# A change to a kernel

A Trainium2 kernel in Tile for eight cores. Each change is traced through the code before it is run; then its result is given, and at the end why.

## The reference

~~~python
import math
import jax, jax.numpy as jnp
from jax import lax
import numpy as np
D_MODEL = 2048
BATCH = 1
SEQ = 512
DEPTH = 1
N_META = 16
BLOCK_Q = 128
SB_HEADS = 8
SB_HEAD_DIM = 128
SB_WIDTH = SB_HEADS * SB_HEAD_DIM
DIFF_HEADS = 8
DIFF_QK_DIM = 64
DIFF_V_DIM = 2 * DIFF_QK_DIM
DIFF_QK_WIDTH = DIFF_HEADS * 2 * DIFF_QK_DIM
DIFF_WIDTH = DIFF_HEADS * DIFF_V_DIM
MIX_WIDTH = SB_WIDTH + DIFF_WIDTH
IN_SIZES = (SB_WIDTH, SB_WIDTH, SB_WIDTH, SB_WIDTH,
            DIFF_QK_WIDTH, DIFF_QK_WIDTH, DIFF_WIDTH, DIFF_WIDTH)
IN_WIDTH = 4 * SB_WIDTH + 2 * DIFF_QK_WIDTH + 2 * DIFF_WIDTH
ROPE_THETA = 500000.0
ROT_DIM = DIFF_QK_DIM // 4
RMS_EPS = 1e-6
SUBLN_EPS = 1e-5
kernel_name = "hybrid_stickbreak_diffattn_layer"
def rms_norm(x, w, eps=RMS_EPS):
    xf = x.astype(jnp.float32)
    y = xf * lax.rsqrt(jnp.mean(xf * xf, axis=-1, keepdims=True) + eps)
    return (y * w.astype(jnp.float32)).astype(x.dtype)
def lambda_init_for(layer):
    return 0.8 - 0.6 * math.exp(-0.3 * layer)
def partial_rope(x, cos, sin):
    half = ROT_DIM // 2
    c = cos[None, :, None, None, :]
    s = sin[None, :, None, None, :]
    x1 = x[..., :half]
    x2 = x[..., half:ROT_DIM]
    return jnp.concatenate([x1 * c - x2 * s, x2 * c + x1 * s, x[..., ROT_DIM:]], axis=-1)
def stick_breaking_block(q, k, v, q_pos, k_pos):
    z = jnp.einsum('bhqd,bhkd->bhqk', q, k) / math.sqrt(q.shape[-1])
    mask = k_pos[None, :] < q_pos[:, None]
    log_beta = jax.nn.log_sigmoid(z)
    log_keep = jnp.where(mask, jax.nn.log_sigmoid(-z), 0.0)
    tail = lax.cumsum(log_keep, axis=3, reverse=True) - log_keep
    a = jnp.where(mask, jnp.exp(log_beta + tail), 0.0)
    return jnp.einsum('bhqk,bhkd->bhqd', a, v)
def diff_attention_block(q, k, v, lam, q_pos, k_pos):
    s = jnp.einsum('bhcqd,bhckd->bhcqk', q, k) / math.sqrt(q.shape[-1])
    mask = k_pos[None, :] <= q_pos[:, None]
    p = jax.nn.softmax(jnp.where(mask, s, -jnp.inf), axis=-1)
    w = p[:, :, 0] - lam * p[:, :, 1]
    return jnp.einsum('bhqk,bhkd->bhqd', w, v)
def setup_float32(seed: int = 0) -> dict:
    key = jax.random.key(0)
    ks = jax.random.split(key, 13)
    f32 = jnp.float32
    x = jax.random.normal(ks[0], (BATCH, SEQ, D_MODEL), f32)
    meta = jax.random.normal(ks[1], (N_META, D_MODEL), f32)
    norm_w = 1.0 + 0.02 * jax.random.normal(ks[2], (DEPTH, D_MODEL), f32)
    w_in = jax.random.normal(ks[3], (DEPTH, D_MODEL, IN_WIDTH), f32) * D_MODEL ** -0.5
    q_norm_w = 1.0 + 0.02 * jax.random.normal(ks[4], (DEPTH, DIFF_QK_DIM), f32)
    k_norm_w = 1.0 + 0.02 * jax.random.normal(ks[5], (DEPTH, DIFF_QK_DIM), f32)
    lambda_q1 = 0.1 * jax.random.normal(ks[6], (DEPTH, DIFF_QK_DIM), f32)
    lambda_k1 = 0.1 * jax.random.normal(ks[7], (DEPTH, DIFF_QK_DIM), f32)
    lambda_q2 = 0.1 * jax.random.normal(ks[8], (DEPTH, DIFF_QK_DIM), f32)
    lambda_k2 = 0.1 * jax.random.normal(ks[9], (DEPTH, DIFF_QK_DIM), f32)
    subln_w = 1.0 + 0.02 * jax.random.normal(ks[10], (DEPTH, DIFF_V_DIM), f32)
    w_out = jax.random.normal(ks[11], (DEPTH, MIX_WIDTH, D_MODEL), f32) * MIX_WIDTH ** -0.5
    return {"x": x, "meta": meta, "norm_w": norm_w, "w_in": w_in,
            "q_norm_w": q_norm_w, "k_norm_w": k_norm_w,
            "lambda_q1": lambda_q1, "lambda_k1": lambda_k1,
            "lambda_q2": lambda_q2, "lambda_k2": lambda_k2,
            "subln_w": subln_w, "w_out": w_out}
def reference_float32(x, meta, norm_w, w_in, q_norm_w, k_norm_w, lambda_q1, lambda_k1,
              lambda_q2, lambda_k2, subln_w, w_out):
    f32 = jnp.float32
    b, seq = x.shape[0], x.shape[1]
    h = jnp.concatenate(
        [jnp.broadcast_to(meta[None].astype(x.dtype), (b, N_META, D_MODEL)), x], axis=1)
    t_all = h.shape[1]
    pos = jnp.arange(t_all, dtype=f32)
    inv_freq = ROPE_THETA ** (-jnp.arange(0, ROT_DIM, 2, dtype=f32) / ROT_DIM)
    ang = pos[:, None] * inv_freq[None, :]
    cos, sin = jnp.cos(ang), jnp.sin(ang)
    split_at = list(np.cumsum(IN_SIZES)[:-1])
    real_blocks = [(N_META + i * BLOCK_Q, N_META + (i + 1) * BLOCK_Q)
                   for i in range(seq // BLOCK_Q)]
    for l in range(DEPTH):
        last = l == DEPTH - 1
        q_start = N_META if last else 0
        blocks = ([] if last else [(0, N_META)]) + real_blocks
        lam_init = lambda_init_for(l)
        u = rms_norm(h, norm_w[l])
        proj = jnp.einsum('btd,de->bte', u, w_in[l])
        sb_q, sb_k, sb_v, sb_g, df_q, df_k, df_v, df_g = jnp.split(proj, split_at, axis=-1)
        def heads(t, n, d):
            return t.reshape(b, t.shape[1], n, d).transpose(0, 2, 1, 3).astype(f32)
        sbq = heads(sb_q[:, q_start:], SB_HEADS, SB_HEAD_DIM)
        sbk = heads(sb_k, SB_HEADS, SB_HEAD_DIM)
        sbv = heads(sb_v, SB_HEADS, SB_HEAD_DIM)
        dq = df_q.reshape(b, t_all, DIFF_HEADS, 2, DIFF_QK_DIM).astype(f32)
        dk = df_k.reshape(b, t_all, DIFF_HEADS, 2, DIFF_QK_DIM).astype(f32)
        dq = partial_rope(rms_norm(dq, q_norm_w[l]), cos, sin).transpose(0, 2, 3, 1, 4)
        dk = partial_rope(rms_norm(dk, k_norm_w[l]), cos, sin).transpose(0, 2, 3, 1, 4)
        dq = dq[:, :, :, q_start:]
        dv = heads(df_v, DIFF_HEADS, DIFF_V_DIM)
        lam = (jnp.exp(jnp.sum(lambda_q1[l].astype(f32) * lambda_k1[l].astype(f32)))
               - jnp.exp(jnp.sum(lambda_q2[l].astype(f32) * lambda_k2[l].astype(f32)))
               + lam_init)
        sb_outs, df_outs = [], []
        for (a, e) in blocks:
            q_pos = jnp.arange(a, e)
            k_pos = jnp.arange(e)
            qa, qe = a - q_start, e - q_start
            sb_outs.append(stick_breaking_block(
                sbq[:, :, qa:qe], sbk[:, :, :e], sbv[:, :, :e], q_pos, k_pos))
            df_outs.append(diff_attention_block(
                dq[:, :, :, qa:qe], dk[:, :, :, :e], dv[:, :, :e], lam, q_pos, k_pos))
        t_q = t_all - q_start
        sb_o = jnp.concatenate(sb_outs, axis=2).transpose(0, 2, 1, 3).reshape(b, t_q, SB_WIDTH)
        df_o = jnp.concatenate(df_outs, axis=2).transpose(0, 2, 1, 3)
        df_o = (rms_norm(df_o, subln_w[l], SUBLN_EPS) * (1.0 - lam_init)).reshape(b, t_q, DIFF_WIDTH)
        mixed = jnp.concatenate(
            [sb_o * jax.nn.silu(sb_g[:, q_start:].astype(f32)),
             df_o * jax.nn.silu(df_g[:, q_start:].astype(f32))], axis=-1).astype(h.dtype)
        y = jnp.einsum('bte,ed->btd', mixed, w_out[l])
        h = jnp.concatenate([h[:, :q_start], h[:, q_start:] + y], axis=1)
    return h[:, N_META:]
_drawn_inputs = setup_float32
def setup_float32(seed=0):
    import zlib
    import numpy as np
    out = dict(_drawn_inputs(seed))
    spreads = {}
    factors = {'norm_w': 3.761,
     'q_norm_w': 8.0,
     'k_norm_w': 8.0,
     'lambda_q1': 6.971,
     'lambda_k2': 8.0,
     'subln_w': 22.897}
    for name, (base, spread) in spreads.items():
        noise = np.random.default_rng([zlib.crc32(name.encode()), seed]).standard_normal(out[name].shape)
        drawn = base * np.exp(spread * noise) if base else spread * noise
        out[name] = __import__('jax').numpy.asarray(drawn.astype(out[name].dtype))
    for name, factor in factors.items():
        out[name] = (out[name] * factor).astype(out[name].dtype)
    return out
def setup_inputs():
    return {k: jnp.asarray(v).astype(jnp.bfloat16) for k, v in setup_float32(0).items()}
def reference(**inputs):
    out = reference_float32(**{k: v.astype(jnp.float32) for k, v in inputs.items()})
    return jax.tree.map(lambda v: v.astype(jnp.bfloat16), out)
~~~

## The kernel

This version passes the check below.

~~~python
import math
import ml_dtypes
import numpy as np
from concourse import mybir
import concourse.bass as bass
from concourse.libnrt import PhysicalAddress, logical_to_physical_core_id, get_dma_mask_from_physical
AF = mybir.ActivationFunctionType
ALU = mybir.AluOpType
AX = mybir.AxisListType
BF = mybir.dt.bfloat16
FH = mybir.dt.float16
F32 = mybir.dt.float32
def input_shard_spec():
    eight = ("core_a", "core_b", "hbm")
    return {"w_out": (None, None, eight), "x": (None, None, eight), "meta": (None, eight), "norm_w": (None, eight)}
def _consts():
    pos = np.arange(528, dtype=np.float64)
    inv = 500000.0 ** (-np.arange(0, 16, 2, dtype=np.float64) / 16)
    ang = pos[:, None] * inv[None, :]
    c, s = np.cos(ang), np.sin(ang)
    row = np.concatenate([c, c, -s, s], axis=1)
    tab = np.zeros((128, 5, 32), np.float32)
    for b in range(4):
        tab[:, b] = row[16 + 128 * b:16 + 128 * (b + 1)]
    tab[112:, 4] = row[:16]
    ident = np.eye(128, dtype=np.float32)
    q = np.arange(128)[:, None]
    k = np.arange(128)[None, :]
    m_sb = np.where(k < q, 0.0, -1e30).astype(np.float32)
    m_df = np.where(k <= q, 0.0, -1e30).astype(np.float32)
    cst = np.concatenate([ident, m_sb, m_df], axis=1)
    return tab.reshape(128, 160), cst.astype(ml_dtypes.bfloat16)
def kernel(tc, ins, outs):
    nc = tc.nc
    x, meta, w, wo, out = ins["x"], ins["meta"], ins["w_in"], ins["w_out"], outs[0]
    tab_np, cst_np = _consts()
    tab_d = nc.inline_tensor(tab_np)
    cst_d = nc.inline_tensor(cst_np)
    lam_init = 0.8 - 0.6 * math.exp(0.0)
    SEGS = [(4, 5), (0, 1), (2, 6), (3, 7)]
    with tc.sbuf_pool(name="sbuf", bufs=1) as pool, tc.sbuf_pool(name="work", bufs=2) as wk, \
            tc.psum_pool(name="pst", bufs=2) as pst, tc.psum_pool(name="psa", bufs=3) as psa, \
            tc.psum_pool(name="pss", bufs=1) as pss, tc.psum_pool(name="psm", bufs=1) as psm:
        pid = nc.sync.partition_id()
        xs = pool.tile([128, 4, 256], BF, name="xs")
        wt = pool.tile([128, 16, 8, 128], BF, name="wt")
        mt = pool.tile([128, 256], BF, name="mt")
        cst = pool.tile([128, 384], BF, name="cst")
        ident, m_sb, m_df = (cst[:, i * 128:(i + 1) * 128] for i in range(3))
        idh = pool.tile([128, 128], FH, name="idh")
        tab = pool.tile([128, 5, 2, 16], F32, name="tab")
        nwb = pool.tile([128, 2], BF, name="nwb")
        wq = pool.tile([128, 2, 64], BF, name="wq")
        lv = pool.tile([128, 4, 64], BF, name="lv")
        sub = pool.tile([128, 1], BF, name="sub")
        subc = pool.tile([128, 1], F32, name="subc")
        Ss = [pool.tile([128, 17 + 128 * (b + 1)], F32, name=f"S{b}") for b in range(4)]
        wot = pool.tile([128, 16, 256], BF, name="wot")
        xv = x[0].rearrange("(b p) d -> p b d", p=128)
        wv = w[0].rearrange("(k p) (s c) -> p k s c", p=128, s=8)
        nc.sync.dma_start(out=xs[:], in_=xv)
        nc.scalar.dma_start(out=cst[:, 0:128], in_=cst_d[:, 0:128])
        nc.scalar.dma_start(out=nwb[:], in_=ins["norm_w"][0].rearrange("(j p) -> p j", p=128))
        nc.vector.memset(mt[:], 0.0)
        nc.scalar.dma_start(out=mt[112:128, :], in_=meta[:, :])
        def load_w(p, j):
            for g in SEGS[p]:
                nc.sync.dma_start(out=wt[:, j::2, g, :], in_=wv[:, j::2, g, bass.ds(pid * 128, 128)])
        def hold_w(p, j):
            for g in SEGS[p]:
                nc.gpsimd.memset(wt[0:1, j, g, 0:1], 0.0)
        mhalf = pool.tile([128, 8], F32, name="mhalf")
        one = pool.tile([128, 1], F32, name="one")
        half = pool.tile([128, 1], F32, name="half")
        nwT = pool.tile([128, 2], F32, name="nwT")
        xTm = pool.tile([128, 8, 32], FH, name="xTm")
        xm = [[pool.tile([128, 256], FH, name=f"xm{j}{h}") for h in range(2)] for j in range(2)]
        xmm = pool.tile([128, 2, 16], FH, name="xmm")
        xTp = [[pool.tile([128, 8, 256], FH, name=f"xTp{j}{h}") for h in range(2)] for j in range(2)]
        ssp = pool.tile([128, 5], F32, name="ssp")
        ssa = pool.tile([128, 8, 5], F32, name="ssa")
        mraw = pool.tile([128, 4, 128], FH, name="mraw")
        aws = [pool.tile([128, 240 + 128 * b + 16], BF, name=f"aw{b}") for b in range(4)]
        wws = [pool.tile([128, 240 + 128 * b + 16], BF, name=f"ww{b}") for b in range(4)]
        yall = [pool.tile([128, 8, 256], BF, name=f"yall{b}") for b in range(4)]
        qk = [pool.tile([128, 5, 128], FH, name=f"qk{b}") for b in range(5)]
        qkS = [pool.tile([128, 2, 128], FH, name=f"qkS{b}") for b in range(5)]
        qkD = [pool.tile([128, 3, 128], FH, name=f"qkD{b}") for b in range(5)]
        raw = [pool.tile([128, 256], FH, name=f"raw{b}") for b in range(5)]
        rw = [pool.tile([128, 256], FH, name=f"rw{b}") for b in range(5)]
        wqk = pool.tile([128, 4, 64], BF, name="wqk")
        m4 = pool.tile([128, 8], F32, name="m4")
        m4e = pool.tile([128, 8], F32, name="m4e")
        vv = [pool.tile([128, 2, 128], BF, name=f"vv{b}") for b in range(5)]
        gss = [pool.tile([128, 4], F32, name=f"gss{b}") for b in range(5)]
        gse = [pool.tile([128, 4], F32, name=f"gse{b}") for b in range(5)]
        rst = [pool.tile([128, 4], F32, name=f"rst{b}") for b in range(5)]
        rr = pool.tile([128, 8], F32, name="rr")
        ms = pool.tile([128, 8], F32, name="ms")
        sst = pool.tile([128, 5], F32, name="sst")
        hr = pool.tile([128, 4], F32, name="hr")
        ls = pool.tile([128, 2], F32, name="ls")
        le = pool.tile([128, 2], F32, name="le")
        nlam = pool.tile([128, 1], F32, name="nlam")
        mps = psm.tile([128, 2, 16], F32, name="mps")
        acc1 = [psa.tile([128, 2, 256], F32, name="acc") for _ in range(2)]
        def wseg(k, p):
            a, b = SEGS[p]
            return wt[:, k, a:b + 1:(b - a), :]
        def xk(k, b):
            return xTp[k % 2][b // 2][:, k // 2, (b % 2) * 128:(b % 2 + 1) * 128]
        def xmk(k):
            return xTm[:, k // 2, (k % 2) * 16:(k % 2 + 1) * 16]
        ET = mybir.EngineType
        load_w(0, 0)
        with tc.collective(replica_groups=[list(range(8))],
                           shared_outs=[t[:] for tt in xTp for t in tt] + [xTm[:], ssa[:]], sems=6) as cc, \
                tc.manual_schedule(engines={ET.PE, ET.Activation, ET.DVE, ET.Pool, ET.SP}):
            xsem = cc.sems
            def gather(i, dst, src):
                cc.remote_dma_broadcast_einops(dst, src, remote_sem=xsem[i], repeat="R p f -> S p R f")
                cc.wait_inc(xsem[i], 16, acquire=[dst])
            nc.scalar.preload_act_table_set("exp_and_others")
            nc.vector.tensor_copy(nwT[:], nwb[:])
            for j in range(2):
                for h in range(2):
                    tp = pst.tile([128, 256], BF, name="tp")
                    for b in range(2):
                        nc.tensor.transpose(tp[:, b * 128:(b + 1) * 128], xs[:, 2 * h + b, j * 128:(j + 1) * 128], ident)
                    nc.vector.tensor_scalar_mul(xm[j][h][:], tp[:], nwT[:, j:j + 1])
            gather(0, xTp[0][0][:], xm[0][0][:])
            gather(1, xTp[0][1][:], xm[0][1][:])
            for b in range(4):
                jk = wk.tile([128, 256], BF, name="junka")
                nc.scalar.activation(jk[:], xs[:, b, :], AF.Square, accum_out=ssp[:, b:b + 1])
            jk = wk.tile([128, 256], BF, name="junka")
            nc.scalar.activation(jk[:], mt[:], AF.Square, accum_out=ssp[:, 4:5])
            tp = pst.tile([128, 2, 128], BF, name="tp")
            for j in range(2):
                nc.tensor.transpose(tp[:, j, :], mt[:, j * 128:(j + 1) * 128], ident)
            nc.vector.tensor_mul(xmm[:], tp[:, :, 112:128], nwT[:].unsqueeze(2).broadcast_to([128, 2, 16]))
            hold_w(0, 1)
            nc.gpsimd.memset(mraw[:], 0.0)
            for b in range(4):
                nc.gpsimd.memset(qk[b][:, 2, 0:64], 0.0)
                nc.gpsimd.memset(qk[b][:, 4, 64:128], 0.0)
            for tl in aws + wws:
                nc.gpsimd.memset(tl[:, 0:112], 0.0)
            for b in range(4):
                nc.gpsimd.memset(Ss[b][:, 16 + 128 * (b + 1):17 + 128 * (b + 1)], 1.0)
            gather(2, xTp[1][0][:], xm[1][0][:])
            gather(3, xTp[1][1][:], xm[1][1][:])
            hold_w(1, 0)
            gather(4, ssa[:], ssp[:])
            gather(5, xTm[:], xmm[:].rearrange("p j t -> p (j t)"))
            load_w(0, 1)
            load_w(1, 0)
            nc.sync.dma_start(out=wq[:, 0, :], in_=ins["q_norm_w"][0].partition_broadcast(128))
            nc.sync.dma_start(out=wq[:, 1, :], in_=ins["k_norm_w"][0].partition_broadcast(128))
            nc.sync.dma_start(out=tab[:].rearrange("p a b c -> p (a b c)"), in_=tab_d[:, :])
            load_w(1, 1)
            nc.sync.dma_start(out=cst[:, 128:384], in_=cst_d[:, 128:384])
            load_w(2, 0)
            for i, n in enumerate(["lambda_q1", "lambda_k1", "lambda_q2", "lambda_k2"]):
                nc.sync.dma_start(out=lv[:, i, :], in_=ins[n][0].partition_broadcast(128))
            nc.sync.dma_start(out=sub[:], in_=ins["subln_w"].rearrange("o p -> p o"))
            load_w(2, 1)
            load_w(3, 0)
            load_w(3, 1)
            nc.sync.dma_start(out=wot[:], in_=wo[0].rearrange("(t p) c -> p t c", p=128))
            for t_, v_ in ((mhalf, -0.5), (one, 1.0), (half, 0.5), (ms, 1.0)):
                nc.vector.memset(t_[:], v_)
            nc.vector.tensor_copy(idh[:], ident)
            nc.vector.tensor_reduce(sst[:], ssa[:].rearrange("p r c -> p c r"), AX.X, ALU.add)
            nc.vector.tensor_scalar(ms[:, 0:5], sst[:], 1.0 / 2048, 1e-6, ALU.mult, ALU.add)
            nc.gpsimd.tensor_tensor(rr[:, 0:5], ms[:, 0:5], mhalf[:, 0:5], ALU.pow)
            nc.vector.tensor_scalar_mul(m4[:], ms[:], 4.0 / 128)
            nc.vector.tensor_scalar_mul(m4e[:], ms[:], 4e-5)
            for tl in yall:
                nc.gpsimd.memset(tl[:], 0.0)
            for j in range(2):
                for h in range(2):
                    for k in range(j, 16, 2):
                        for b in (2 * h, 2 * h + 1):
                            nc.tensor.matmul(acc1[h][:, b % 2, :], xk(k, b), wseg(k, 0),
                                             start=(k == 0 and b % 2 == 0), stop=(k == 15), skip_group_check=True)
                for k in range(j, 16, 2):
                    nc.tensor.matmul(mps[:, 0, :], wt[:, k, 5, :], xmk(k), start=(k == 0), stop=(k == 15),
                                     skip_group_check=True)
            nc.vector.tensor_copy(mraw[:, 1, 112:128], mps[:, 0, :])
        acc = {}
        def proj(key, p, b, k0, k1):
            if k0 == 0:
                acc[key] = psa.tile([128, 256], F32, name="acc")
            for k in range(k0, k1):
                nc.tensor.matmul(acc[key][:], xk(k, b), wseg(k, p),
                                 start=(k == 0), stop=(k == 15))
        def rope(v, b, n):
            t1 = wk.tile([128, n, 16], F32, name="t1")
            t2 = wk.tile([128, n, 2, 8], F32, name="t2")
            cb = tab[:, b, 0:1, :].broadcast_to([128, n, 16])
            sbt = tab[:, b, 1:2, :].broadcast_to([128, n, 16])
            nc.vector.tensor_mul(t1[:], v, cb)
            nc.vector.tensor_mul(t2[:], v.rearrange("p n (h e) -> p n h e", h=2)[:, :, ::-1, :],
                                 sbt.rearrange("p n (h e) -> p n h e", h=2))
            nc.vector.tensor_add(v, t1[:], t2[:].rearrange("p n h e -> p n (h e)"))
        def GR(b):
            return (0, 1, 2, 3) if b < 4 else (2, 3)
        def DE(b):
            src = acc1[b // 2][:, b % 2, :]
            if b < 2:
                nc.scalar.activation(raw[b][:], src, AF.Copy, scale=rr[:, b:b + 1])
            else:
                nc.vector.tensor_scalar_mul(raw[b][:], src, rr[:, b:b + 1])
        def DQ(b):
            for g in GR(b):
                j = wk.tile([128, 64], F32, name="jg")
                nc.scalar.activation(j[:], raw[b][:, g * 64:(g + 1) * 64], AF.Square, accum_out=gss[b][:, g:g + 1])
        def DP(b):
            lo = GR(b)[0]
            nc.gpsimd.tensor_scalar(gse[b][:, lo:4], gss[b][:, lo:4], 1.0 / 64, 1e-6, ALU.mult, ALU.add)
            nc.gpsimd.tensor_tensor(rst[b][:, lo:4], gse[b][:, lo:4], mhalf[:, lo:4], ALU.pow)
        def DW(b):
            lo = GR(b)[0]
            nc.vector.tensor_mul(rw[b][:, lo * 64:], raw[b][:, lo * 64:],
                                 wqk[:, lo:4, :].rearrange("p g d -> p (g d)"))
        def DF(b):
            qkb = qk[b][:].rearrange("p s (c d) -> p (s c) d", c=2)
            lo = 1 if b < 4 else 2
            nc.vector.tensor_mul(qkb[:, 4 + lo:8, :], rw[b][:, lo * 64:].rearrange("p (g d) -> p g d", d=64),
                                 rst[b][:, lo:4].unsqueeze(2).broadcast_to([128, 4 - lo, 64]))
            if b < 4:
                nc.vector.tensor_scalar_mul(qkb[:, 8, :], rw[b][:, 0:64], rst[b][:, 0:1])
            rope(qkb[:, 4 + lo:(9 if b < 4 else 8), 0:16], b, 4 if b < 4 else 2)
        def smallc():
            nc.vector.tensor_scalar_mul(wqk[:, 0:2, :], wq[:, 0:1, :].broadcast_to([128, 2, 64]), 0.125)
            nc.vector.tensor_copy(wqk[:, 2:4, :], wq[:, 1:2, :].broadcast_to([128, 2, 64]))
            nc.vector.tensor_scalar_mul(hr[:], rr[:, 0:4], 0.5)
        def consts():
            nc.vector.tensor_scalar_mul(subc[:], sub[:], 1.0 - lam_init)
            lj = wk.tile([128, 2, 64], F32, name="lj")
            for i in range(2):
                nc.vector.scalar_tensor_tensor(lj[:, i, :], lv[:, 2 * i, :], 1.0, lv[:, 2 * i + 1, :], ALU.mult,
                                               ALU.mult, accum_out=ls[:, i:i + 1])
            nc.scalar.activation(le[:], ls[:], AF.Exp)
            nc.vector.tensor_sub(nlam[:], le[:, 1:2], le[:, 0:1])
            nc.vector.tensor_scalar_add(nlam[:], nlam[:], -lam_init)
        sacc = {}
        def S(b, h):
            if b == 0 and h == 0:
                sacc[0] = psa.tile([128, 2, 256], F32, name="acc")
            if b == 2 and h == 0:
                sacc[1] = pss.tile([128, 2, 256], F32, name="sacc", offset=0)
            for k in range(h * 8, h * 8 + 8):
                nc.tensor.matmul(sacc[b // 2][:, b % 2, :], xk(k, b), wseg(k, 1),
                                 start=(k == 0 and b % 2 == 0), stop=(k == 15), skip_group_check=True)
        def SE(b):
            for c in (b - 1, b):
                src = sacc[b // 2][:, c % 2, :].rearrange("p (s c) -> p s c", s=2)
                nc.scalar.activation(qk[c][:, 0:2, :], src, AF.Copy, scale=rr[:, c:c + 1])
        def TD(b):
            tp = pst.tile([128, 3, 128], FH, name="tp")
            for s in range(3):
                nc.tensor.transpose(tp[:, s, :], qk[b][:, 2 + s, :], idh[:])
            if b < 3:
                nc.scalar.copy(qkD[b][:], tp[:])
            else:
                nc.vector.tensor_copy(qkD[b][:], tp[:])
        def TS(b):
            tp = pst.tile([128, 2, 128], FH, name="tp")
            for s in range(2):
                nc.tensor.transpose(tp[:, s, :], qk[b][:, s, :], idh[:])
            if b < 2:
                nc.scalar.copy(qkS[b][:], tp[:])
            else:
                nc.vector.tensor_copy(qkS[b][:], tp[:])
        def KDb():
            mnp = pst.tile([128, 128], FH, name="tp")
            nc.tensor.transpose(mnp[:], mraw[:, 1, :], idh[:])
            nc.scalar.activation(raw[4][:, 128:256], mnp[:], AF.Copy, scale=rr[:, 4:5])
        def KSa():
            for k in range(16):
                nc.tensor.matmul(mps[:, 1, :], wt[:, k, 1, :], xmk(k), start=(k == 0), stop=(k == 15),
                                 skip_group_check=True)
            nc.scalar.copy(mraw[:, 0, 112:128], mps[:, 1, :])
        def KSb():
            mnp = pst.tile([128, 128], FH, name="tp")
            nc.tensor.transpose(mnp[:], mraw[:, 0, :], idh[:])
            nc.scalar.activation(qk[4][:, 1, :], mnp[:], AF.Copy, scale=rr[:, 4:5])
        def Kc(s):
            tp = pst.tile([128, 128], FH, name="tp")
            nc.tensor.transpose(tp[:], qk[4][:, s, :], idh[:])
            dst = qkS[4][:, 1, 112:128] if s == 1 else qkD[4][:, 1, 112:128]
            nc.scalar.copy(dst, tp[:, 112:128])
        def VMa():
            mps2 = psm.tile([128, 2, 16], F32, name="mps")
            for s in (0, 1):
                for k in range(16):
                    nc.tensor.matmul(mps2[:, s, :], wt[:, k, SEGS[2][s], :], xmk(k), start=(k == 0),
                                     stop=(k == 15), skip_group_check=True)
            nc.vector.tensor_copy(mraw[:, 2:4, 112:128], mps2[:])
        def VMb():
            mnp = pst.tile([128, 2, 128], FH, name="tp")
            for s in range(2):
                nc.tensor.transpose(mnp[:, s, :], mraw[:, 2 + s, :], idh[:])
            nc.scalar.activation(vv[0][:], mnp[:], AF.Copy, scale=rr[:, 4:5])
        def VE(b):
            nc.scalar.activation(vv[b + 1][:], acc[("v", b)][:].rearrange("p (s c) -> p s c", s=2), AF.Copy,
                                 scale=rr[:, b:b + 1])
        def M3(b, h):
            proj(("v", b), 2, b, h * 8, h * 8 + 8)
            if h == 1:
                VE(b)
        scn = [0]
        e5s, es, ss = {}, {}, {}
        def scores(b, qT, qs, ks, mask):
            n = 128 * (b + 1)
            if b == 3:
                sc = pss.tile([128, 1024], F32, name=f"scw{scn[0]}", offset=0)
                o = 496
            else:
                sc = pss.tile([128, 512], F32, name=f"sc{scn[0]}", offset=2048 * (scn[0] % 2))
                o = 0
            scn[0] += 1
            lq = qT[b][:, qs, :]
            nc.tensor.matmul(sc[:, o:o + 16], lq, qT[4][:, ks, 112:128], start=True, stop=(b == 3),
                             skip_group_check=True)
            for c in range(b + 1):
                nc.tensor.matmul(sc[:, o + 16 + c * 128:o + 144 + c * 128], lq, qT[c][:, ks, :],
                                 start=(b == 3 and c == 0), stop=(c < b), skip_group_check=True)
            nc.tensor.matmul(sc[:, o + n - 112:o + 16 + n], ident, mask, start=False, stop=True, skip_group_check=True)
            return sc[:, o:o + 16 + n]
        kps = {}
        def SSa(b):
            L = 16 + 128 * (b + 1)
            sc = scores(b, qkS, 0, 1, m_sb)
            t = wk.tile([128, 528], F32, name="t")
            nc.scalar.activation(t[:, 0:L], sc, AF.Tanh, scale=-0.5 / math.sqrt(128.0))
            kp = kps[b] = wk.tile([128, 528], F32, name="kp")
            nc.scalar.activation(kp[:, 0:L], t[:, 0:L], AF.Identity, scale=0.5, bias=half[:])
        def SSb(b):
            L = 16 + 128 * (b + 1)
            S = Ss[b]
            nc.vector.tensor_tensor_scan(out=S[:, 0:L][:, ::-1], data0=kps[b][:, 0:L][:, ::-1],
                                         data1=one[:].broadcast_to([128, L]), initial=1.0,
                                         op0=ALU.mult, op1=ALU.mult)
        def SSc(b):
            L = 16 + 128 * (b + 1)
            eng = nc.vector if b == 3 else nc.gpsimd
            eng.tensor_tensor(aws[b][:, 112:112 + L], Ss[b][:, 1:L + 1], Ss[b][:, 0:L], ALU.subtract)
        def SD(b, c):
            L = 16 + 128 * (b + 1)
            sc = scores(b, qkD, 2 - 2 * c, 1, m_df)
            mx = wk.tile([128, 1], F32, name="mx")
            nc.vector.tensor_reduce(mx[:], sc, AX.X, ALU.max, negate=True)
            e = es[b, c] = wk.tile([128, 528], BF, name=f"e{c}")
            s = ss[b, c] = wk.tile([128, 1], F32, name=f"s{c}")
            nc.scalar.activation(e[:, 0:L], sc, AF.Exp, bias=mx[:], accum_out=s[:])
        def SDb(b):
            L = 16 + 128 * (b + 1)
            ri = wk.tile([128, 1], F32, name="ri")
            nc.vector.reciprocal(ri[:], ss[b, 1][:])
            cf = wk.tile([128, 1], F32, name="cf")
            nc.vector.scalar_tensor_tensor(cf[:], ss[b, 0][:], nlam[:], ri[:], ALU.mult, ALU.mult)
            e5 = e5s[b] = pool.tile([128, 1], F32, name=f"e5{b}")
            nc.vector.scalar_tensor_tensor(e5[:], ss[b, 0][:], m4e[:, b:b + 1], ss[b, 0][:], ALU.mult, ALU.mult)
            nc.vector.scalar_tensor_tensor(wws[b][:, 112:112 + L], es[b, 1][:, 0:L], cf[:], es[b, 0][:, 0:L],
                                           ALU.mult, ALU.add)
        gates = [pool.tile([128, 256], F32, name=f"gates{b}") for b in range(4)]
        mixT = [pool.tile([128, 256], BF, name=f"mixT{b}") for b in range(4)]
        mixall = [pool.tile([128, 8, 256], BF, name=f"mixall{b}") for b in range(4)]
        yb = [pool.tile([128, 256], BF, name=f"yb{b}") for b in range(4)]
        sTs, mixs, ros, oas = {}, {}, {}, {}
        def M4(b, h):
            proj(("g", b), 3, b, h * 8, h * 8 + 8)
        def GE(b):
            a = acc[("g", b)]
            tg = wk.tile([128, 256], F32, name="tg")
            nc.scalar.activation(tg[:], a[:], AF.Tanh, scale=hr[:, b:b + 1])
            nc.vector.scalar_tensor_tensor(gates[b][:], tg[:], 1.0, a[:], ALU.add, ALU.mult)
        def T(b):
            for vi, src in ((0, aws[b]), (1, wws[b])):
                tp = pst.tile([128, 5, 128], BF, name="tp")
                sT = sTs[b, vi] = wk.tile([128, 5, 128], BF, name=f"sT{vi}")
                n = b + 2
                for c in range(n):
                    nc.tensor.transpose(tp[:, c, :], src[:, c * 128:(c + 1) * 128], ident)
                if vi == 0:
                    nc.vector.tensor_copy(sT[:, 0:n, :], tp[:, 0:n, :])
                else:
                    nc.scalar.copy(sT[:, 0:n, :], tp[:, 0:n, :])
        def PV(b):
            n = b + 2
            o = psa.tile([128, 256], F32, name="acc")
            for vi in (1, 0):
                for c in range(n):
                    nc.tensor.matmul(o[:, vi * 128:(vi + 1) * 128], sTs[b, vi][:, c, :], vv[c][:, vi, :],
                                     start=(c == 0), stop=(c == n - 1))
            mix = mixs[b] = wk.tile([128, 256], BF, name="mix")
            jo = wk.tile([128, 128], F32, name="jo")
            os_ = wk.tile([128, 1], F32, name="os")
            nc.scalar.activation(jo[:], o[:, 128:256], AF.Square, accum_out=os_[:])
            nc.vector.scalar_tensor_tensor(mix[:, 0:128], o[:, 0:128], hr[:, b:b + 1], gates[b][:, 0:128],
                                           ALU.mult, ALU.mult)
            nc.vector.scalar_tensor_tensor(os_[:], os_[:], m4[:, b:b + 1], e5s[b][:], ALU.mult, ALU.add)
            ro = ros[b] = wk.tile([128, 1], F32, name="ro")
            nc.gpsimd.tensor_tensor(ro[:], os_[:], mhalf[:, 0:1], ALU.pow)
            oas[b] = o
        def PVb(b):
            nc.vector.scalar_tensor_tensor(mixs[b][:, 128:256], oas[b][:, 128:256], ros[b][:], gates[b][:, 128:256],
                                           ALU.mult, ALU.mult)
        def MT(b):
            tp = pst.tile([128, 2, 128], BF, name="tp")
            for j in range(2):
                nc.tensor.transpose(tp[:, j, :], mixs[b][:, j * 128:(j + 1) * 128], ident)
            nc.vector.tensor_copy(mixT[b][:, 0:128], tp[:, 0, :])
            nc.vector.tensor_scalar_mul(mixT[b][:, 128:256], tp[:, 1, :], subc[:])
            cc.remote_dma_broadcast_einops(mixall[b][:], mixT[b][:], remote_sem=sems[b], repeat="R p f -> S p R f")
            cc.wait_inc(sems[b], 16, acquire=[mixall[b][:]])
        def send_mask(src, dst):
            return get_dma_mask_from_physical(src, dst) if src != dst else 0xFFFF
        def send_y(b):
            for arm in tc.SwitchCoreId(engines=[ET.Pool], n=128):
                rank = arm.logical % 8
                root = arm.logical - rank
                cores = [logical_to_physical_core_id(root + r, arm.node_id_4) for r in range(8)]
                pa = PhysicalAddress.from_phys(cores[0], node_id=arm.node_id_4)
                cc.remote_dma(yall[b][:, rank, :], yb[b][:], remote_sem=sems[4 + b], pid=pa.pnc, routing_id=pa.rid,
                              dma_engine_mask=send_mask(int(arm) % 128, cores[0]))
                if rank == 0:
                    cc.wait_inc(sems[4 + b], sum(bin(send_mask(c, cores[0])).count("1") for c in cores),
                                acquire=[yall[b][:]])
        def O(b):
            y = psa.tile([128, 256], F32, name="acc")
            for i in range(16):
                j, r = i // 8, i % 8
                nc.tensor.matmul(y[:], mixall[b][:, r, j * 128:(j + 1) * 128], wot[:, j * 8 + r, :],
                                 start=(i == 0), stop=(i == 15))
            nc.vector.tensor_add(yb[b][:], y[:], xs[:, b, :])
            send_y(b)
        with tc.collective(replica_groups=[list(range(8))],
                           shared_outs=[t[:] for t in mixall] + [t[:] for t in yall], sems=8) as cc:
            sems = cc.sems
            with tc.manual_schedule(engines={ET.PE, ET.Pool, ET.Activation, ET.DVE, ET.SP}):
                S(0, 0)
                DE(0), DE(2), DE(1), DE(3), smallc()
                S(1, 0)
                DQ(0), DW(0), KDb(), DQ(1), DW(1), DP(0), DW(2), DW(3)
                S(2, 0)
                DP(1), DQ(2), DF(0), DQ(4), DP(2), DW(4), DF(1)
                S(3, 0)
                DQ(3), DP(4), DF(2), DP(3), DF(4)
                S(0, 1), S(1, 1), SE(1), KSa(), TD(0), DF(3), S(2, 1), TD(1), TS(0), TS(1), Kc(3), KSb()
                S(3, 1), SE(3), consts(), TD(2), TD(3), Kc(1), VMa(), TS(2), TS(3)
                SSa(3), M3(0, 0), SSb(3), VMb(), M3(0, 1), SD(3, 0), M3(1, 0), SSc(3), M3(1, 1), SD(3, 1), M3(2, 0)
                SSa(2), SDb(3), SSb(2), SSc(2), M3(2, 1), SD(2, 0), M3(3, 0), SD(2, 1)
                M3(3, 1), SDb(2), SSa(1), M4(3, 0), SSb(1), SSc(1), SD(1, 0), T(3)
                M4(3, 1), SD(1, 1), GE(3), PV(3), SDb(1), SSa(0)
                M4(2, 0), SSb(0), SSc(0), PVb(3), T(2), SD(0, 0), M4(2, 1), GE(2), MT(3), SD(0, 1), PV(2), SDb(0)
                M4(1, 0), PVb(2), T(1), M4(1, 1), GE(1), MT(2), PV(1)
                T(0), M4(0, 0), PVb(1), O(3), MT(1), M4(0, 1), GE(0), PV(0), O(2), PVb(0), MT(0), O(1), O(0)
        for b in (3, 2, 1, 0):
            nc.sync.dma_start(out=out[0, b * 128:(b + 1) * 128, :], in_=yall[b][:].rearrange("p r c -> p (r c)"))
~~~

## The check

Each version is built for the chip and then run in the instruction-level simulator with its race detector on. The run must end, and the outputs must be finite and agree with the reference within bounds. A version can fail by a data race, a semaphore race, a deadlock, NaN or inf, wrong values, a read of memory that it has not written, or a refusal by the build. The simulator fills memory that was never written with NaN and refuses most reads of bytes that still belong to an earlier tile. Tile gives a tile its slot at its first write; tiles of one tag take their slots in the order in which the code first writes them, while other ready work may be reordered; a deadlock over slots is found when the kernel is built.

## Change 1, to the kernel above

~~~diff
--- before.py
+++ after.py
@@ -1,4 +1,5 @@
 import math
+from contextlib import ExitStack
 import ml_dtypes
 import numpy as np
 from concourse import mybir
@@ -113,15 +114,23 @@
             return xTm[:, k // 2, (k % 2) * 16:(k % 2 + 1) * 16]
         ET = mybir.EngineType
         load_w(0, 0)
+        order = ExitStack()
+        order.enter_context(tc.manual_schedule(engines={ET.PE, ET.Activation, ET.DVE, ET.Pool, ET.SP}))
+        warm = pool.tile([128, 512], BF, name="warm")
+        nc.gpsimd.memset(warm[:], 0.0)
+        wps = psa.tile([128, 512], F32, name="acc")
+        def heat(n):
+            for _ in range(n):
+                nc.tensor.matmul(wps[:], warm[:, 0:128], warm[:], start=True, stop=True, skip_group_check=True)
         with tc.collective(replica_groups=[list(range(8))],
-                           shared_outs=[t[:] for tt in xTp for t in tt] + [xTm[:], ssa[:]], sems=6) as cc, \
-                tc.manual_schedule(engines={ET.PE, ET.Activation, ET.DVE, ET.Pool, ET.SP}):
+                           shared_outs=[t[:] for tt in xTp for t in tt] + [xTm[:], ssa[:]], sems=6) as cc:
             xsem = cc.sems
             def gather(i, dst, src):
                 cc.remote_dma_broadcast_einops(dst, src, remote_sem=xsem[i], repeat="R p f -> S p R f")
                 cc.wait_inc(xsem[i], 16, acquire=[dst])
             nc.scalar.preload_act_table_set("exp_and_others")
             nc.vector.tensor_copy(nwT[:], nwb[:])
+            heat(4)
             for j in range(2):
                 for h in range(2):
                     tp = pst.tile([128, 256], BF, name="tp")
@@ -148,11 +157,11 @@
                 nc.gpsimd.memset(tl[:, 0:112], 0.0)
             for b in range(4):
                 nc.gpsimd.memset(Ss[b][:, 16 + 128 * (b + 1):17 + 128 * (b + 1)], 1.0)
+            gather(4, ssa[:], ssp[:])
+            gather(5, xTm[:], xmm[:].rearrange("p j t -> p (j t)"))
             gather(2, xTp[1][0][:], xm[1][0][:])
             gather(3, xTp[1][1][:], xm[1][1][:])
             hold_w(1, 0)
-            gather(4, ssa[:], ssp[:])
-            gather(5, xTm[:], xmm[:].rearrange("p j t -> p (j t)"))
             load_w(0, 1)
             load_w(1, 0)
             nc.sync.dma_start(out=wq[:, 0, :], in_=ins["q_norm_w"][0].partition_broadcast(128))
@@ -178,21 +187,22 @@
             nc.vector.tensor_scalar_mul(m4e[:], ms[:], 4e-5)
             for tl in yall:
                 nc.gpsimd.memset(tl[:], 0.0)
+            heat(6)
             for j in range(2):
                 for h in range(2):
                     for k in range(j, 16, 2):
                         for b in (2 * h, 2 * h + 1):
                             nc.tensor.matmul(acc1[h][:, b % 2, :], xk(k, b), wseg(k, 0),
                                              start=(k == 0 and b % 2 == 0), stop=(k == 15), skip_group_check=True)
-                for k in range(j, 16, 2):
-                    nc.tensor.matmul(mps[:, 0, :], wt[:, k, 5, :], xmk(k), start=(k == 0), stop=(k == 15),
-                                     skip_group_check=True)
+            for k in range(16):
+                nc.tensor.matmul(mps[:, 0, :], wt[:, k, 5, :], xmk(k), start=(k == 0), stop=(k == 15),
+                                 skip_group_check=True)
             nc.vector.tensor_copy(mraw[:, 1, 112:128], mps[:, 0, :])
         acc = {}
-        def proj(key, p, b, k0, k1):
-            if k0 == 0:
+        def proj(key, p, b, h):
+            if h == 0:
                 acc[key] = psa.tile([128, 256], F32, name="acc")
-            for k in range(k0, k1):
+            for k in range(h, 16, 2):
                 nc.tensor.matmul(acc[key][:], xk(k, b), wseg(k, p),
                                  start=(k == 0), stop=(k == 15))
         def rope(v, b, n):
@@ -251,7 +261,7 @@
                 sacc[0] = psa.tile([128, 2, 256], F32, name="acc")
             if b == 2 and h == 0:
                 sacc[1] = pss.tile([128, 2, 256], F32, name="sacc", offset=0)
-            for k in range(h * 8, h * 8 + 8):
+            for k in range(h, 16, 2):
                 nc.tensor.matmul(sacc[b // 2][:, b % 2, :], xk(k, b), wseg(k, 1),
                                  start=(k == 0 and b % 2 == 0), stop=(k == 15), skip_group_check=True)
         def SE(b):
@@ -308,7 +318,7 @@
             nc.scalar.activation(vv[b + 1][:], acc[("v", b)][:].rearrange("p (s c) -> p s c", s=2), AF.Copy,
                                  scale=rr[:, b:b + 1])
         def M3(b, h):
-            proj(("v", b), 2, b, h * 8, h * 8 + 8)
+            proj(("v", b), 2, b, h)
             if h == 1:
                 VE(b)
         scn = [0]
@@ -372,7 +382,7 @@
         yb = [pool.tile([128, 256], BF, name=f"yb{b}") for b in range(4)]
         sTs, mixs, ros, oas = {}, {}, {}, {}
         def M4(b, h):
-            proj(("g", b), 3, b, h * 8, h * 8 + 8)
+            proj(("g", b), 3, b, h)
         def GE(b):
             a = acc[("g", b)]
             tg = wk.tile([128, 256], F32, name="tg")
@@ -441,23 +451,23 @@
         with tc.collective(replica_groups=[list(range(8))],
                            shared_outs=[t[:] for t in mixall] + [t[:] for t in yall], sems=8) as cc:
             sems = cc.sems
-            with tc.manual_schedule(engines={ET.PE, ET.Pool, ET.Activation, ET.DVE, ET.SP}):
-                S(0, 0)
-                DE(0), DE(2), DE(1), DE(3), smallc()
-                S(1, 0)
-                DQ(0), DW(0), KDb(), DQ(1), DW(1), DP(0), DW(2), DW(3)
-                S(2, 0)
-                DP(1), DQ(2), DF(0), DQ(4), DP(2), DW(4), DF(1)
-                S(3, 0)
-                DQ(3), DP(4), DF(2), DP(3), DF(4)
-                S(0, 1), S(1, 1), SE(1), KSa(), TD(0), DF(3), S(2, 1), TD(1), TS(0), TS(1), Kc(3), KSb()
-                S(3, 1), SE(3), consts(), TD(2), TD(3), Kc(1), VMa(), TS(2), TS(3)
-                SSa(3), M3(0, 0), SSb(3), VMb(), M3(0, 1), SD(3, 0), M3(1, 0), SSc(3), M3(1, 1), SD(3, 1), M3(2, 0)
-                SSa(2), SDb(3), SSb(2), SSc(2), M3(2, 1), SD(2, 0), M3(3, 0), SD(2, 1)
-                M3(3, 1), SDb(2), SSa(1), M4(3, 0), SSb(1), SSc(1), SD(1, 0), T(3)
-                M4(3, 1), SD(1, 1), GE(3), PV(3), SDb(1), SSa(0)
-                M4(2, 0), SSb(0), SSc(0), PVb(3), T(2), SD(0, 0), M4(2, 1), GE(2), MT(3), SD(0, 1), PV(2), SDb(0)
-                M4(1, 0), PVb(2), T(1), M4(1, 1), GE(1), MT(2), PV(1)
-                T(0), M4(0, 0), PVb(1), O(3), MT(1), M4(0, 1), GE(0), PV(0), O(2), PVb(0), MT(0), O(1), O(0)
+            S(0, 0)
+            DE(0), DE(2), DE(1), DE(3), smallc()
+            S(1, 0)
+            DQ(0), DW(0), KDb(), DQ(1), DW(1), DP(0), DW(2), DW(3)
+            S(2, 0)
+            DP(1), DQ(2), DF(0), DQ(4), DP(2), DW(4), DF(1)
+            S(3, 0)
+            DQ(3), DP(4), DF(2), DP(3), DF(4)
+            S(0, 1), S(1, 1), SE(1), KSa(), TD(0), DF(3), S(2, 1), TD(1), TS(0), TS(1), Kc(3), KSb()
+            S(3, 1), SE(3), consts(), TD(2), TD(3), Kc(1), VMa(), TS(2), TS(3)
+            SSa(3), M3(0, 0), SSb(3), VMb(), M3(0, 1), SD(3, 0), M3(1, 0), SSc(3), M3(1, 1), SD(3, 1), M3(2, 0)
+            SSa(2), SDb(3), SSb(2), SSc(2), M3(2, 1), SD(2, 0), M3(3, 0), SD(2, 1)
+            M3(3, 1), SDb(2), SSa(1), M4(3, 0), SSb(1), SSc(1), SD(1, 0), T(3)
+            M4(3, 1), SD(1, 1), GE(3), PV(3), SDb(1), SSa(0)
+            M4(2, 0), SSb(0), SSc(0), PVb(3), T(2), SD(0, 0), M4(2, 1), GE(2), MT(3), SD(0, 1), PV(2), SDb(0)
+            M4(1, 0), PVb(2), T(1), M4(1, 1), GE(1), MT(2), PV(1)
+            T(0), M4(0, 0), PVb(1), O(3), MT(1), M4(0, 1), GE(0), PV(0), O(2), PVb(0), MT(0), O(1), O(0)
+        order.close()
         for b in (3, 2, 1, 0):
             nc.sync.dma_start(out=out[0, b * 128:(b + 1) * 128, :], in_=yall[b][:].rearrange("p r c -> p (r c)"))
~~~

### Trace

1. The diff, hunk by hunk.
 - Import: `ExitStack`.
 - Head: `order` opens one `tc.manual_schedule` over PE, Activation, DVE, Pool and SP. New SBUF tile `warm` [128,512] BF, memset on Pool. New PSUM tile `wps` [128,512] F32, tag `acc` of `psa`. `heat(n)` is defined and `heat(4)` runs before the transposes; the first collective now sits inside the schedule.
 - Gathers 4 (`ssa`, `xsem[4]`) and 5 (`xTm`, `xsem[5]`) move ahead of 2 and 3 and of `hold_w(1, 0)`.
 - `heat(6)` goes before the `acc1` loop. The `mps[:, 0, :]` matmuls leave the j loop and run k = 0..15 afterwards.
 - `proj` takes `h` and walks `range(h, 16, 2)`; `M3` and `M4` pass `h`. `S` walks the same range.
 - The second schedule is removed, its body dedented, and `order.close()` follows the second collective.

2. Operands of the heat matmul. `nc.gpsimd.memset(warm[:], 0.0)` writes all 512 columns before either operand is read: the stationary operand is `warm[:, 0:128]`, the moving one is 128×512 bf16. The output is 512 fp32 = 2048 bytes, exactly one bank, in PSUM and written by PE. `warm` adds 1 KiB per partition; `wt` at 32 KiB, with `xTp`, `yall` and `mixall` at 16 KiB each, are the largest residents, so the growth is small. Both operands start at partition 0. The operands are legal and every byte read has been written.

3. Bank count. `pst` holds two banks (its largest tile is 5·128·2 = 1280 bytes), `psa` three, `pss` 4096 bytes = two, `psm` one: eight in all. `acc1` was already 2048 bytes per tile, so `wps` under tag `acc` leaves the size at one bank and the sum at eight.

4. Do three `acc` slots suffice, with one more tile in the tag? First writes now run `wps` (heat(4)), `acc1[0]`, `acc1[1]`, `sacc[0]` (S(0,0)), `("v",0)`, and so on. The `tile()` calls for `acc1` come before the one for `wps`, but a slot is given at first write. `wps` takes one, `acc1` two: full. `sacc[0]` then needs a release. The last accessor of `wps` is the sixth matmul of `heat(6)`, which precedes the `acc1` matmuls on PE and so precedes S(0,0). No reader of `wps` exists to wait for. After that the live set is `acc1[0]`, `acc1[1]`, `sacc[0]`, the same three as before. `("v",0)` waits for `acc1`'s readers: DE(0) and DE(1) on Activation, DE(2) and DE(3) on DVE, all placed ahead of M3(0,0) and dependent only on matmuls already issued. No slot cycle appears.

5. Reuse of the `wps` bank by `sacc[0]`: both writers are PE, and the Trainium skill's PSUM page states that matmuls start and complete in program order. S(0,0) at k=0 has `start=True`, which clears the bank's written bits over the quadrants. Stale zeros or bits from heating therefore do not enter the sums.

6. Accumulation flags under the parity split. For `proj`, h=0 gives k = 0,2,…,14 and h=1 gives 1,3,…,15. The first matmul issued is k=0 with start, a middle one such as k=8 has neither flag, and the last is k=15 with stop. M3(0,0) comes before M3(0,1), M4(3,0) before M4(3,1), and likewise for every b. `if h == 0` allocates exactly once. All sixteen k occur once.

7. `S` shares a bank between b=0 and b=1. S(0,0) k=0 clears the bank; S(1,0) k=0 has `start` false because `b % 2` is 1, so columns 256..511 find clear bits and overwrite. No later start hits that bank: S(0,1) begins at k=1. The pair 2,3 in `pss` behaves the same; the `scores` tiles that reuse that space first appear at SSa(3), after `SE(3)` reads the bank. The values match up to summation order.

8. `mps`: k=0 starts and k=15 stops, now contiguous. The bank's next start is `KSa`, later on PE, and it writes columns 16..31. Does that wipe `mps[:, 0, :]`? It clears bits only, and the copy into `mraw[:, 1, 112:128]` is tracked against it in the same tile. Segment 5 belongs to SEGS[0], loaded by `load_w(0, 0)` and `load_w(0, 1)` for both parities.

9. Does moving gathers 4 and 5 leave a source unwritten? `ssp` columns 0..3 and 4 are written by the Square activations above; `xmm` by the `tensor_mul` above. Each gather has its own semaphore and a wait for 16, so exchanging the order mixes no counts. All cores run one order: 0, 1, 4, 5, 2, 3. `xm[1][0]` and `xm[1][1]` come from DVE before any wait on gathered data, since the `ssa` reduction is later on DVE. No core withholds a send because of a receive.

10. Does Pool's fixed order form a loop with SP? `load_w(0, 1)` overwrites the byte of `hold_w(0, 1)`, and `load_w(1, 0)` that of `hold_w(1, 0)`; both memsets precede the loads and depend on no load. `heat(4)` waits only for Pool's `warm` memset, Pool's first instruction in the schedule. `heat(6)` needs nothing new.

11. The removed second schedule carried no explicit wait; `send_y`, `wait_inc` and their semaphores are unchanged. Each collective now opens and closes inside the schedule. What instructions those edges emit is not printed. From the printed lines every core reaches the second collective without needing data from it, and the yall memsets precede it on Pool. The output DMAs stay outside both contexts and read `yall` behind its `wait_inc` acquire.

12. Weighing. No failing line was found. The riskiest new access is `wps` taking one of three `acc` slots; `heat(6)` ending on PE before S(0,0) closes it. The remaining uncertainty is the inverted nesting of collective and schedule, whose builder code is not printed. The forecast is a pass.

Verdict before the run: it passes the check (chance of passing: 77 in 100).

### Result

The version passed the check.

## Why change 1 passed

A near version gave wrong values:

~~~text
AssertionError: relative error 1.581507e-01 > 2e-2
assert 0.15815067787812884 < 0.02
~~~

From that version to this one:

~~~diff
--- before.py
+++ after.py
@@ -262,5 +262,5 @@
             if b == 2 and h == 0:
                 sacc[1] = pss.tile([128, 2, 256], F32, name="sacc", offset=0)
-            for k in range(h):
+            for k in range(h, 16, 2):
                 nc.tensor.matmul(sacc[b // 2][:, b % 2, :], xk(k, b), wseg(k, 1),
                                  start=(k == 0 and b % 2 == 0), stop=(k == 15), skip_group_check=True)
~~~

A place that could easily break is the regrouping of the contraction in `S`. The line `for k in range(h, 16, 2)` keeps it whole: h=0 runs k = 0, 2, …, 14 and h=1 runs k = 1, 3, …, 15, so all 16 chunks enter each sum once. `start=(k == 0 and b % 2 == 0)` clears the bank's written bits once, in `S(0, 0)` or `S(2, 0)`. The odd block's k=0 finds clear bits and overwrites, and every later k adds; these accumulation rules are the Trainium skill's on PSUM.

The near version differs only in `for k in range(h)`. Its h=0 calls issue no matmul and its h=1 calls issue k=0 alone, one chunk of 16. `SE` then copies truncated stick-breaking queries and keys into `qk[c][:, 0:2, :]`. Those bytes are written and finite, so the run reached the comparison and stopped at relative error 1.581507e-01 against 2e-2. The differential half, the gates and the meta keys of `KSa` do not use this loop. That the result needs all 16 chunks follows from the code.

The heat matmuls are harmless: they end on PE before `S(0, 0)` first writes `sacc[0]`, and nothing reads `wps`.

The trace in hindsight. The forecast was right. Steps 6 and 7 decided it: the parity split covers each k once and the bank shared by two blocks is cleared once. Step 4 is false in saying the DE calls are "dependent only on matmuls already issued": they also scale by `rr[:, b:b + 1]`, which Pool's `pow` makes from `ms`, and so from the `ssa` of gather 4. That gather needs nothing from these slots, so the absence of a cycle stands. Steps 11 and 12 left the nesting of the collectives inside `order` to unprinted builder code; the pass settles that it builds and runs in the simulator, and says nothing of a chip. Step 12 named the `wps` slot as the riskiest point; the near version shows that the regrouped k loop was exposed too.

To carry over. When a contraction split over two calls is regrouped by parity, list the k values of both calls: each chunk must occur exactly once, and the chunk that carries `start` must be issued before every other chunk of the sums still open in its bank over the same quadrants.
